# A change to a kernel

A Trainium2 kernel in raw Bass. Each change is traced through the code before it is run; then its result is given, and at the end why.

## The inputs

From the reference program:

~~~python
D_MODEL = 1024
BATCH = 1
SEQ = 512
DEPTH = 2
GRID_W = 64
CTX_LEN = 256
N_MIXERS = 4
KIND_POOL = 0
KIND_CONV = 1
KIND_MLA = 2
KIND_DIFF = 3
ATTN_KINDS = (KIND_MLA, KIND_DIFF)
Q_BLOCK = 128
ROPE_BASE = 10000.0
NORM_EPS = 1e-6
D_FF = 4 * D_MODEL
POOL_WINDOWS = (2, 4, 8, 16)
POOL_GROUP = D_MODEL // len(POOL_WINDOWS)
CONV_WIDTH = 3
MLA_HEADS = D_MODEL // 128
MLA_NOPE = 128
MLA_ROPE = 64
MLA_V = 128
MLA_Q_LORA = 3 * D_MODEL // 8
MLA_KV_LORA = D_MODEL // 4
MLA_SCALE = (MLA_NOPE + MLA_ROPE) ** -0.5
DIFF_HEADS = D_MODEL // 128
DIFF_HEAD_DIM = D_MODEL // (2 * DIFF_HEADS)
DIFF_SCALE = DIFF_HEAD_DIM ** -0.5
kernel_name = "hybrid_interleaved_diffusion_trunk"
_drawn_inputs = setup_inputs
def setup_inputs(seed: int = 0) -> dict:
    key = jax.random.key(seed)
    k = jax.random.split(key, 24)
    def nrm(i, shape, scale):
        return jax.random.normal(k[i], shape, jnp.float32) * scale
    n_pool = len(range(KIND_POOL, DEPTH, N_MIXERS))
    n_conv = len(range(KIND_CONV, DEPTH, N_MIXERS))
    n_mla = len(range(KIND_MLA, DEPTH, N_MIXERS))
    n_diff = len(range(KIND_DIFF, DEPTH, N_MIXERS))
    D = D_MODEL
    return dict(
        x=nrm(0, (BATCH, SEQ, D), 1.0),
        c=nrm(1, (BATCH, D), 1.0),
        ctx=nrm(2, (BATCH, CTX_LEN, D), 1.0),
        c_ctx=nrm(3, (D,), 1.0),
        ada_w=nrm(4, (DEPTH, D, 6 * D), 0.5 * D ** -0.5),
        ada_b=nrm(5, (DEPTH, 6 * D), 0.02),
        norm_g=1.0 + nrm(6, (DEPTH, 4, D), 0.05),
        ffn_w1=nrm(7, (DEPTH, D, D_FF), D ** -0.5),
        ffn_w2=nrm(8, (DEPTH, D_FF, D), D_FF ** -0.5),
        pool_w=nrm(9, (n_pool, len(POOL_WINDOWS), POOL_GROUP, POOL_GROUP), POOL_GROUP ** -0.5),
        pool_scale=1.0 + nrm(10, (n_pool, D), 0.1),
        conv_in_w=nrm(11, (n_conv, D, 3 * D), D ** -0.5),
        conv_w=nrm(12, (n_conv, CONV_WIDTH, D), CONV_WIDTH ** -0.5),
        conv_out_w=nrm(13, (n_conv, D, D), D ** -0.5),
        mla_w_down=nrm(14, (n_mla, D, MLA_Q_LORA + MLA_KV_LORA + MLA_ROPE), D ** -0.5),
        mla_g_q=1.0 + nrm(15, (n_mla, MLA_Q_LORA), 0.05),
        mla_g_kv=1.0 + nrm(16, (n_mla, MLA_KV_LORA), 0.05),
        mla_w_uq=nrm(17, (n_mla, MLA_Q_LORA, MLA_HEADS * (MLA_NOPE + MLA_ROPE)), MLA_Q_LORA ** -0.5),
        mla_w_ukv=nrm(18, (n_mla, MLA_KV_LORA, MLA_HEADS * (MLA_NOPE + MLA_V)), MLA_KV_LORA ** -0.5),
        mla_w_o=nrm(19, (n_mla, MLA_HEADS * MLA_V, D), (MLA_HEADS * MLA_V) ** -0.5),
        diff_w_qkv=nrm(20, (n_diff, D, 3 * D), D ** -0.5),
        diff_lambda=nrm(21, (n_diff, 4, DIFF_HEAD_DIM), 0.1),
        diff_g_subln=1.0 + nrm(22, (n_diff, 2 * DIFF_HEAD_DIM), 0.05),
        diff_w_o=nrm(23, (n_diff, D, D), D ** -0.5),
    )
def setup_inputs(seed=0):
    import zlib
    import numpy as np
    out = dict(_drawn_inputs(seed))
    spreads = {}
    factors = {}
    for name, (base, spread) in spreads.items():
        noise = np.random.default_rng([zlib.crc32(name.encode()), seed]).standard_normal(out[name].shape)
        drawn = base * np.exp(spread * noise) if base else spread * noise
        out[name] = __import__('jax').numpy.asarray(drawn.astype(out[name].dtype))
    for name, factor in factors.items():
        out[name] = (out[name] * factor).astype(out[name].dtype)
    return out
~~~

## The kernel

This version passes the check below. Parts that the changes do not touch are left out, as marked.

~~~python
from contextlib import ExitStack
import concourse.bass as bass
from concourse import mybir
F32 = mybir.dt.float32
F32R = mybir.dt.float32r
ALU = mybir.AluOpType
ACT = mybir.ActivationFunctionType
P = 128
D = 1024
NC = D // P
T = 512
NT = T // P
H = D // 2
Q = D // 4
# ... lines 15 to 19 left out
BAND_CHUNK = 2 * BAND_GROUP
BAND = P + WINDOWS[-1]
PAD = WINDOWS[BAND_GROUP - 1] // 2
# ... lines 23 to 41 stand in the diff
PRE_GATE, PRE_F = 8, 12
SUMS = [(2 * c, 2 * c + 1) for c in range(4)] + [(PRE_GATE + c,) for c in range(4)] + [(PRE_F + 2 * c, PRE_F + 2 * c + 1) for c in range(4)]
# ... lines 44 to 59 stand in the diff
            return stack.enter_context(nc.sbuf_tensor(name, shape, dt))
        def sem(name):
            return ctx.enter_context(nc.semaphore(name))
        xs = sb("xs", [P, NT, D])
        y = sb("y", [P, NT * D])
        in_hi = sb("in_hi", [P, NC, T], F32R)
        in_lo = sb("in_lo", [P, NC, T], F32R)
# ... lines 67 to 72 stand in the diff
        with ExitStack() as early:
            sb("pool_unit", [P, 2 * UK * UN], F32, early)
# ... lines 75 to 79 left out
            pool_row = sb("pool_row", [P, D], F32, early)
        w_parts = sb("w_parts", [P, W_SLOTS, 2, UK * UN], F32R)
# ... lines 82 to 87 stand in the diff
        g_four = sb("g_four", [P, Q])
        work = sb("work", [P, 2, T])
# ... lines 90 to 98 left out
        ones = sb("ones", [P, P])
# ... lines 100 to 103 left out
        ps = ctx.enter_context(nc.psum_tensor("ps", [P, 8, T], F32))
        rows_dram = nc.dram_tensor("rows_dram", (len(LATER_SEGS), D), F32, kind="Internal").ap()
        y_feat = y[:, :].rearrange("p (n t) -> p n t", n=NC)
        y_tok = y[:, :].rearrange("p (j d) -> p j d", j=NT)
# ... lines 108 to 114 left out
        junk = work
        SH, TMP, SH_F, TMP_F, A, A_F, A_BY_W = (mod[:, i, :] for i in range(7))
# ... lines 117 to 122 stand in the diff
        g_in = sem("g_in")
        ones_ready, ident_zero, ident_ready, eps_ready, picks_step = sem("ones_ready"), sem("ident_zero"), sem("ident_ready"), sem("eps_ready"), sem("picks_step")
        zero_ready, wide_zero, gate_g_zero, gate_g_in = sem("zero_ready"), sem("wide_zero"), sem("gate_g_zero"), sem("gate_g_in")
# ... lines 126 to 138 left out
        x1_new, x1_sq, x1_rms, x1_rcp, x1_norm = sem("x1_new"), sem("x1_sq"), sem("x1_rms"), sem("x1_rcp"), sem("x1_norm")
        x1_turned, xt_copied, f_made, f_hi, f_lo = sem("x1_turned"), sem("xt_copied"), sem("f_made"), sem("f_hi"), sem("f_lo")
        ada_used, sum_zero, row_summed, row_made, row_out = sem("ada_used"), sem("sum_zero"), sem("row_summed"), sem("row_made"), sem("row_out")
# ... lines 142 to 147 stand in the diff
        c_copied, cu_ready, cu_pad = sem("c_copied"), sem("cu_ready"), sem("cu_pad")
# ... lines 149 to 163 stand in the diff
            slot = (raw[:, 1, :], ada_raw[:, 0:2, :].rearrange("p a d -> p (a d)"),
                    ada_sum[:, :, :].rearrange("p a d -> p (a d)"), mod_rows[:, :, :].rearrange("p a d -> p (a d)"),
                    y[:, 0:2 * D], y[:, 2 * D:4 * D], raw[:, 0, :],
                    win[:, 0:4, :].rearrange("p a t -> p (a t)"), win[:, 4:8, :].rearrange("p a t -> p (a t)"))[PRE_SLOTS[i]]
            return slot.rearrange("p (k n) -> p k n", k=NC)
        def pre_value(i):
# ... lines 170 to 175 stand in the diff
            return 4 <= n < 8
        def cols_value(n):
            return n + 1 if n < 4 else 4 if n < 8 else n - 3
        def quarter(n):
            return slice(n * Q, (n + 1) * Q)
        def pool_banks(g):
            return ps[:, 0:2, :].rearrange("p a (t n) -> p (a t) n", n=Q)
        def window_bank(n):
# ... lines 184 to 196 stand in the diff
            elif u == 2:
# ... lines 198 to 212 stand in the diff
            return slice(t * P, (t + n) * P)
# ... lines 214 to 225 left out
        def wait_pos(eng, s, value):
            if value > 0:
                eng.wait_ge(s, value)
# ... lines 229 to 239 left out
        def _(sp):
# ... lines 241 to 271 left out
            def load(u):
# ... lines 273 to 280 left out
                elif CONV_U <= u < OUT_U:
# ... lines 282 to 288 left out
                    else:
                        n = (g // 3) * UN
                        sp.dma_start(raw_cols(u), w_rows(rows[:, n:n + UN])).then_inc(done, 16)
                elif OUT_U <= u < FFN_U[1]:
                    g, kk = (u - OUT_U) // 2, (u - OUT_U) % 2
# ... lines 294 to 300 stand in the diff
                        kk, n = j % 2, j // 2
                    if j < 4:
                        src = ffn_w1[layer, kk * UK * P:(kk + 1) * UK * P, q * QF + n * UN:q * QF + (n + 1) * UN]
# ... lines 304 to 309 stand in the diff
            for i in range(2, 10):
# ... lines 311 to 314 left out
            load(2)
            for i in range(PRE_F + 6, len(PRE)):
# ... lines 317 to 323 stand in the diff
            for t in range(NT):
                for i, h in enumerate((1, 0)):
                    sp.wait_ge(x_new, 2 * NT + 2 * t + i + 1)
                    sp.dma_start(out[0, toks(t), half(h)], xs[:, t, half(h)]).then_inc(out_done, 16)
# ... lines 328 to 337 stand in the diff
                n = k * UN + cols[m]
                s = u % W_SLOTS
                return three(bank(p, m)[:, tokens], w_hi[:, s, n:n + P], w_lo[:, s, n:n + P],
                             in_hi[:, chunk, tokens], in_lo[:, chunk, tokens], start, stop)
            def tok_products(u, k, t, p, chunk, start, stop):
                s = u % W_SLOTS
                return three(bank(p, t), mid_hi[:, chunk, toks(t)], mid_lo[:, chunk, toks(t)],
# ... lines 345 to 356 stand in the diff
                if m == 3 and u - 1 in ROW_AT:
                    pe.wait_ge(row_made, ROW_AT[u - 1] + 1)
            def feat_pair(u, p, free, cols=COLS, next_free=None):
                need_weights(u)
                for k in range(UK):
                    for m in range(4):
                        if k == 0:
                            free(m)
                            row_taken(u, m)
                        last = feat_products(u, k, m, p, k, cols, ALL, k == 0, False)
# ... lines 367 to 373 stand in the diff
                    last.then_inc(bank_done, 1)
            def first_pair(b, u, p, cols=COLS):
                for side in (0, 1):
                    tokens = toks(2 * side, 2)
                    pe.wait_ge(h_lo, tile_value(b, 2 * side + 1))
                    for kk in (0, 1):
                        need_weights(u + kk)
                        if kk == 0 or side == 0:
                            for k in range(UK):
                                for m in range(4):
# ... lines 384 to 389 left out
                                    last = feat_products(u + kk, k, m, p, kk * UK + k, cols, tokens,
                                                         kk == 0 and k == 0, kk == 1 and k == UK - 1)
                            if side == 1:
                                last.then_inc(unit_done, 1)
                        else:
                            for m in range(4):
# ... lines 396 to 417 stand in the diff
                    pe.wait_ge(h_lo, tile_value(b, 0 if t == 1 else 1))
# ... lines 419 to 432 stand in the diff
                p0, p1 = LAST_PAIRS[b]
                need_weights(u)
# ... lines 435 to 444 left out
                for t in range(NT):
# ... lines 446 to 457 left out
                    for k in range(UK):
                        if b < 3 and (t, k) == (NT - 1, 0):
# ... lines 460 to 486 stand in the diff
                pe.wait_ge(pre_in[PRE_SLOTS[i]], pre_value(i))
                n = sums_of(i)
                first, last = i == SUMS[n][0], i == SUMS[n][-1]
# ... lines 490 to 684 left out
            last_pairs(2, OUT_U, lambda h, t: conv_free(6 + h, t), lambda k: pe.wait_ge(g_lo, k + 1))
            ffn(1)
# ... lines 687 to 712 stand in the diff
# ... lines 713 to 735 left out
            def boundary(b):
# ... lines 737 to 755 left out
# ... lines 756 to 771 stand in the diff
# ... lines 772 to 905 left out
        def _(dve):
# ... lines 907 to 909 left out
            def add_ada(i):
# ... lines 911 to 914 left out
# ... lines 915 to 936 stand in the diff
                nc.vector.tensor_tensor(y_tok[:, t, half(h)], y_half(b, t, h), gate_row[:, half(h)], ALU.mult).then_inc(v_ready, 1)
            def free_banks(b, t):
                for h in range(2):
# ... lines 940 to 946 stand in the diff
# ... lines 947 to 975 left out
            def boundary(b):
# ... lines 977 to 986 left out
# ... lines 987 to 993 stand in the diff
# ... lines 994 to 996 left out
# ... lines 997 to 1003 stand in the diff
# ... lines 1004 to 1011 left out
            def finish_row(s):
# ... lines 1013 to 1019 stand in the diff
                    dve.wait_ge(g_in, 64 * (1 + sum(z not in (SHIFT_M, SHIFT_F) for _, z in LATER_SEGS[:s])))
                    if seg in (GATE_M, GATE_F):
# ... lines 1022 to 1025 left out
            def step(u):
                if u not in FIRST_UNITS:
                    split_lo(u + 2)
                for i, at in enumerate(LATER_AT):
                    if at == u:
                        add_ada(i)
# ... lines 1032 to 1047 stand in the diff
            nc.vector.reciprocal(silu_t[:, 2, :], silu_t[:, 1, :]).then_inc(silu_step, 1)
# ... lines 1049 to 1278 left out
            boundary(2)
# ... lines 1280 to 1291 stand in the diff
                for h in (1, 0):
# ... lines 1293 to 1296 left out
        def _(pool):
# ... lines 1298 to 1336 left out
            clear_sum(1)
# ... lines 1338 to 1343 stand in the diff
                pool.wait_ge(row_summed, s + 1)
                if s + 2 < len(LATER_SEGS):
                    clear_sum(s + 2)
                pool.wait_ge(row_made, s + 1)
                pool.dma_start(rows_dram[s].rearrange("(j n) -> j n", j=4), fin[0:P:32, :]).then_inc(row_out, 16)
                if seg not in (SHIFT_M, SHIFT_F):
                    gs[0] += 1
# ... lines 1351 to 1356 stand in the diff
                    pool.dma_start(gate_row[:, :], rows_dram[s:s + 1, :].to_broadcast([P, D])).then_inc(gate_in, 16)
                elif seg in (SCALE_M, SCALE_F):
                    wait_pos(pool, h_scaled, NT * b)
                    pool.dma_start(a_row, rows_dram[s:s + 1, :].to_broadcast([P, D])).then_inc(a_in, 16)
                else:
# ... lines 1362 to 1369 stand in the diff
# ... lines 1370 to 1382 left out
~~~

## The check

Each version is built for the chip and then run in the instruction-level simulator with its race detector on. The run must end, and the outputs must be finite and agree with the reference within bounds. A version can fail by a data race, a semaphore race, a deadlock, NaN or inf, wrong values, a read of memory that it has not written, or a refusal by the build. The simulator fills memory that was never written with NaN and refuses most reads of bytes that still belong to an earlier tile.

## Change 1, to the kernel above

~~~diff
--- before.py
+++ after.py
@@ -23,19 +23,31 @@
 UK, UN = 4, 512
 QUARTERS = 4
 QF = FF // QUARTERS
-Q_UNITS = 8
+SEVEN = 7
+SEVEN_QUARTERS = QUARTERS - 1
+FFN_UNITS = SEVEN_QUARTERS * (4 + SEVEN) + 8
 POOL_U = 0
-FFN_U = (1, 1 + 4 * Q_UNITS + 16)
-CONV_U = 1 + 4 * Q_UNITS
+CONV_U = 1 + FFN_UNITS
 OUT_U = CONV_U + 12
-UNITS = FFN_U[1] + 4 * Q_UNITS
+FFN_U = (1, OUT_U + 4)
+UNITS = FFN_U[1] + FFN_UNITS
 RAW_SLOTS, W_SLOTS = 2, 3
 CV_GROUPS = (0, 1, 3, 4)
 CV_COLS = (0, 256, 128, 384)
 FIRST_UNITS = (FFN_U[0], CONV_U, FFN_U[1])
-FFN_P = (0, 24)
-CONV_P, OUT_P = 16, 22
-LAST_PAIRS = {1: (FFN_P[0] + 14, FFN_P[0] + 15), 2: (OUT_P, OUT_P + 1), 3: (FFN_P[1] + 14, FFN_P[1] + 15)}
+FFN_PAIRS = 2 * SEVEN_QUARTERS + 4
+CONV_P, OUT_P = FFN_PAIRS, FFN_PAIRS + 6
+FFN_P = (0, OUT_P + 2)
+LAST_PAIRS = {1: (FFN_P[0] + FFN_PAIRS - 2, FFN_P[0] + FFN_PAIRS - 1), 2: (OUT_P, OUT_P + 1),
+              3: (FFN_P[1] + FFN_PAIRS - 2, FFN_P[1] + FFN_PAIRS - 1)}
+A11, A12, R, Q_, N, S, A22 = range(SEVEN)
+CHAIN = ("x", "z", "y", "y", "x", "x", "x")
+CHAIN_BEFORE = (None, None, None, R, A11, N, S)
+TARGET = ((0, 0, 1), (0, 0, 1), (1, 1, -1), (0, 1, -1), (0, 1, -1), (1, 1, -1), (1, 0, 1))
+TARGET_NEW = (A11, R, Q_, A22)
+PART = ((0, 0, False), (1, 0, False), (0, 1, True), (1, 1, False), (1, 1, True), (0, 1, True), (1, 0, True))
+READ = ((A11, 0), (A11, 1), (A12, 0), (A12, 1), (R, 0), (R, 1), (N, 0), (Q_, 0), (Q_, 1), (N, 1), (S, 0), (S, 1), (A22, 0), (A22, 1))
+FFN_READS = SEVEN_QUARTERS * len(READ) + 2 * NT
 SHIFT_M, SCALE_M, GATE_M, SHIFT_F, SCALE_F, GATE_F = range(6)
 PRE = ([(s, c) for c in range(4) for s in (SCALE_M, SHIFT_M)] + [(GATE_M, c) for c in range(4)]
        + [(s, c) for c in range(4) for s in (SCALE_F, SHIFT_F)])
@@ -44,16 +56,29 @@
 PRE_SLOTS = (4, 5, 0, 1, 2, 3, 6, 0, 1, 2, 3, 6, 7, 8, 1, 2, 3, 7, 8, 2)
 LATER_SEGS = ((0, GATE_F), (1, SCALE_M), (1, SHIFT_M), (1, GATE_M), (1, SCALE_F), (1, SHIFT_F), (1, GATE_F))
 ADA_SLOTS = 3
-LATER_AT = [4 + i for i in range(24)] + [28, 28, 29, 29, 30, 30, 35, 35] + [36 + i // 2 for i in range(16)] + [52 + i for i in range(8)]
+QUARTER_U = 4 + SEVEN
+LATER_AT = ([FFN_U[0] + at for at in (2, 2, 3, 3)] + [FFN_U[0] + QUARTER_U + at for at in (0, 1, 1, 2)]
+            + [FFN_U[0] + QUARTER_U + 3] * 2 + [FFN_U[0] + 2 * QUARTER_U + at for at in (0, 0, 1, 1, 2, 2)]
+            + [FFN_U[0] + 2 * QUARTER_U + 3] * 2 + [FFN_U[0] + 3 * QUARTER_U + at for at in (0, 0, 1, 1, 2, 2)]
+            + [FFN_U[0] + 3 * QUARTER_U + at for at in (3, 3, 4, 4, 5, 5)] + [CONV_U + 2] * 2
+            + [CONV_U + 3 + i // 2 for i in range(16)]
+            + [FFN_U[1] + at for at in (2, 2, 3, 3)] + [FFN_U[1] + QUARTER_U + at for at in (0, 1, 1, 2)])
 ROW_AT_UNIT = [LATER_AT[NC * s + NC - 1] + 1 for s in range(len(LATER_SEGS))]
 ROW_AT = {LATER_AT[NC * s + NC - 1] + 1: s for s in range(len(LATER_SEGS))}
 V_SHIFT, V_SCALE, V_FSHIFT, V_FSCALE, V_G, V_FG, V_CONV, V_END = 0, 8, 16, 24, 32, 40, 48, 72
 ADA_BANK = 2
 TURN_AT = (6, 10)
 BANKS = ((0, 1, 4, 5), (2, 3, 6, 7))
+def quarter_of(p):
+    layer = 0 if p < CONV_P else 1
+    at = p - FFN_P[layer]
+    q = min(at // 2, SEVEN_QUARTERS)
+    return layer, q, at - 2 * q
 def banks(p):
-    first = 0 if p < CONV_P or p >= FFN_P[1] else 1
-    return BANKS[first if p % 2 == 0 else 1 - first]
+    if CONV_P <= p < FFN_P[1]:
+        return BANKS[(p - CONV_P) % 2]
+    layer, q, at = quarter_of(p)
+    return BANKS[(layer + q + at) % 2]
 def trunk(nc, x, c, ada_w, ada_b, norm_g, ffn_w1, ffn_w2, pool_w, pool_scale, conv_in_w, conv_w, conv_out_w, out):
     with ExitStack() as ctx:
         def sb(name, shape, dt=F32, stack=ctx):
@@ -67,6 +92,12 @@
         with ExitStack() as early:
             xn_tok = sb("xn_tok", [P, NT * D], F32, early)
             win = sb("win", [P, NC, T], F32, early)
+        with ExitStack() as early:
+            ops_hi = sb("ops_hi", [P, 4, UK, 2 * P], F32R, early)
+            ops_sum = sb("ops_sum", [P, 4, UK, 2 * P], F32, early)
+        with ExitStack() as early:
+            sb("under_ops", [P, 4, UK, 2 * P], F32R, early)
+            ops_lo = sb("ops_lo", [P, 4, UK, 2 * P], F32R, early)
         mid_hi = sb("mid_hi", [P, NC, T], F32R)
         mid_lo = sb("mid_lo", [P, NC, T], F32R)
         raw = sb("raw", [P, RAW_SLOTS, UK * UN])
@@ -82,6 +113,12 @@
         w_hi, w_lo = w_parts[:, :, 0, :], w_parts[:, :, 1, :]
         ada_raw = sb("ada_raw", [P, ADA_SLOTS, D])
         ada_sum = sb("ada_sum", [P, 2, D])
+        with ExitStack() as early:
+            sb("under_s", [P, UK, 2 * P], F32, early)
+            s_sum = sb("s_sum", [P, UK, 2 * P], F32, early)
+        with ExitStack() as early:
+            r_hi = sb("r_hi", [P, UK, 2 * P], F32R, early)
+            s_lo = sb("s_lo", [P, UK, 2 * P], F32R, early)
         mod_rows = sb("mod_rows", [P, 2, D])
         gate_row = sb("gate_row", [P, D])
         fin = sb("fin", [P, Q])
@@ -117,6 +154,7 @@
         c_in, vec_in, row_in, gate_row_in, out_done = sem("c_in"), sem("vec_in"), sem("row_in"), sem("gate_row_in"), sem("out_done")
         x_in = [sem(f"x_in{j}") for j in range(NT)]
         raw_in = [sem(f"raw_in{s}") for s in range(RAW_SLOTS)]
+        part_in = [sem(f"part_in{s}") for s in range(RAW_SLOTS)]
         pre_in = [sem(f"pre_in{s}") for s in range(9)]
         ada_in = [sem(f"ada_in{s}") for s in range(ADA_SLOTS)]
         bias_in = [sem(f"bias_in{s}") for s in range(2)]
@@ -142,6 +180,7 @@
         gate_in, a_in, sh_in = sem("gate_in"), sem("a_in"), sem("sh_in")
         w_hi_ready, w_lo_ready, unit_done, bank_done = sem("w_hi_ready"), sem("w_lo_ready"), sem("unit_done"), sem("bank_done")
         relu_done, hid_hi, hid_sq, hid_lo = sem("relu_done"), sem("hid_hi"), sem("hid_sq"), sem("hid_lo")
+        op_made, op_sum, op_hi, op_lo = sem("op_made"), sem("op_sum"), sem("op_hi"), sem("op_lo")
         y_sum, y_sq, y_eps, y_rms, y_rcp = sem("y_sum"), sem("y_sq"), sem("y_eps"), sem("y_rms"), sem("y_rcp")
         v_ready, x_new, x_sq, x_rms, x_rcp = sem("v_ready"), sem("x_new"), sem("x_sq"), sem("x_rms"), sem("x_rcp")
         h_scaled, h_full, h_turned, h_hi, h_lo = sem("h_scaled"), sem("h_full"), sem("h_turned"), sem("h_hi"), sem("h_lo")
@@ -149,15 +188,29 @@
         z_mid, z_left, z_ready = sem("z_mid"), sem("z_left"), sem("z_ready")
         gated, g_hi, g_lo = sem("gated"), sem("g_hi"), sem("g_lo")
         block = ctx.enter_context(nc.Block())
+        def added(u):
+            return seven_of(u) is not None and PART[seven_of(u)[2]][2]
+        def wait_raw(eng, u):
+            slot = u % RAW_SLOTS
+            if added(u):
+                eng.wait_ge(part_in[slot], 16 * sum(added(v) for v in range(slot, u + 1, RAW_SLOTS)))
+            else:
+                eng.wait_ge(raw_in[slot], raw_value(u))
         def raw_value(u):
             n = 0
             for v in range(u % RAW_SLOTS, u + 1, RAW_SLOTS):
+                if added(v):
+                    continue
                 n += 32 if CONV_U <= v < OUT_U and (v - CONV_U) // 2 in CV_GROUPS else 16
             return n
         def raw_cols(u, cols=slice(0, UN)):
             return raw[:, u % RAW_SLOTS, :].rearrange("p (k n) -> p k n", k=UK)[:, :, cols]
         def w_rows(w):
             return w.rearrange("(k p) n -> p k n", p=P)
+        def seven_part(u):
+            layer, q, s = seven_of(u)
+            kk, h, _ = PART[s]
+            return w_rows(ffn_w2[layer, q * QF + kk * UK * P:q * QF + (kk + 1) * UK * P, h * UN:(h + 1) * UN])
         def ada_rows(layer):
             return ada_w[layer].rearrange("(p k) n -> p k n", k=NC)
         def pre_slot(i):
@@ -170,6 +223,9 @@
             return 16 * PRE_SLOTS[:i + 1].count(PRE_SLOTS[i])
         def sums_of(i):
             return next(n for n, pair in enumerate(SUMS) if i in pair)
+        def row_bank(s):
+            p, _ = pair_of(ROW_AT_UNIT[s])
+            return bank(p + 1 if CONV_P <= p < FFN_P[1] else p - 1, 3)
         def sums_bank(n):
             return ADA_BANK + n % 2
         def is_gate(n):
@@ -184,13 +240,46 @@
             return (6, 7, 4, 5)[n - BAND_CHUNK]
         def bank(p, m):
             return ps[:, banks(p)[m], :]
+        def stage(layer, q):
+            return layer * SEVEN_QUARTERS + q
+        def done_before(p):
+            if CONV_P <= p < FFN_P[1]:
+                stages = SEVEN_QUARTERS
+            else:
+                layer, q, _ = quarter_of(p)
+                stages = stage(layer, q)
+            return 4 * p + 2 * SEVEN * stages
         def done_value(p, m):
             for first, second in LAST_PAIRS.values():
                 if p == first:
-                    return 4 * first + 2 * m + 1
+                    return done_before(first) + 2 * m + 1
                 if p == second:
-                    return 4 * first + 2 * m + 2
-            return 4 * p + m + 1
+                    return done_before(first) + 2 * m + 2
+            return done_before(p) + m + 1
+        def first_pair_of(layer, q):
+            return FFN_P[layer] + 2 * q
+        def quarter_unit(layer, q):
+            return FFN_U[layer] + q * QUARTER_U
+        def seven_done(layer, q, s, t):
+            return done_before(first_pair_of(layer, q)) + 8 + 2 * s + t + 1
+        def seven_of(u):
+            for layer in (0, 1):
+                q, j = divmod(u - FFN_U[layer], QUARTER_U)
+                if 0 <= q < SEVEN_QUARTERS and j >= 4:
+                    return layer, q, j - 4
+            return None
+        def pair_of(u):
+            if CONV_U <= u < FFN_U[1]:
+                return CONV_P + (u - CONV_U) // 2, (u - CONV_U) % 2
+            layer = 0 if u < CONV_U else 1
+            q = min((u - FFN_U[layer]) // QUARTER_U, SEVEN_QUARTERS)
+            j = u - quarter_unit(layer, q)
+            return first_pair_of(layer, q) + j // 2, j % 2
+        def seven_bank(layer, q, s, t):
+            p = first_pair_of(layer, q)
+            if CHAIN[s] == "y":
+                return ps[:, banks(p + 1)[t], :]
+            return ps[:, banks(p)[t if CHAIN[s] == "x" else 2 + t], :]
         def wait_unit(eng, u):
             if u == POOL_U:
                 eng.wait_ge(pool_done, GROUPS)
@@ -198,15 +287,33 @@
                 eng.wait_ge(unit_done, 2)
             elif u == 3:
                 eng.wait_ge(bank_done, done_value(0, 3))
-            elif (u - 1) % 2 == 0:
-                eng.wait_ge(unit_done, (u - 1) // 2 + 1)
+            elif seven_of(u):
+                eng.wait_ge(bank_done, seven_done(*seven_of(u), 1))
             else:
-                eng.wait_ge(bank_done, done_value((u - 1) // 2, 3))
+                p, second = pair_of(u)
+                if second:
+                    eng.wait_ge(bank_done, done_value(p, 3))
+                else:
+                    eng.wait_ge(unit_done, p + 1)
         def hid(layer, q, n):
             return (layer * QUARTERS + q) * NC + n
-        def y_value(layer, q, h, t):
-            first = (layer * QUARTERS + q) * 2 * NT
-            return first + (2 * t + h if q == QUARTERS - 1 else h * NT + t) + 1
+        def made(layer, q, n):
+            return stage(layer, q) * NC + n + 1
+        def last_hid(layer, n):
+            return layer * NC + n
+        def op_value(layer, q, s):
+            return stage(layer, q) * SEVEN + s + 1
+        def sum_value(layer, q, s):
+            return stage(layer, q) * 4 + (S, R, N, Q_).index(s) + 1
+        def read_value(layer, q, s, t):
+            return layer * FFN_READS + q * len(READ) + READ.index((s, t)) + 1
+        def y_value(layer, h, t):
+            return layer * FFN_READS + SEVEN_QUARTERS * len(READ) + 2 * t + h + 1
+        a11, a21, a12, a22 = (ops_sum[:, i] for i in range(4))
+        n_sum, r_sum, q_sum = a11, a21, a12
+        HI = (ops_hi[:, 0], ops_hi[:, 2], r_hi[:, :, :], ops_hi[:, 1], ops_hi[:, 0], ops_hi[:, 2], ops_hi[:, 3])
+        LO = (ops_hi[:, 1], ops_hi[:, 3], ops_lo[:, 1], ops_lo[:, 2], ops_lo[:, 0], s_lo[:, :, :], ops_lo[:, 3])
+        FULL = (a11, a12, r_sum, q_sum, n_sum, s_sum[:, :, :], a22)
         def half(h):
             return slice(h * H, (h + 1) * H)
         def toks(t, n=1):
@@ -294,7 +401,8 @@
                     sp.dma_start(raw_cols(u), w_rows(conv_out_w[0, kk * UK * P:(kk + 1) * UK * P, g * UN:(g + 1) * UN])).then_inc(done, 16)
                 else:
                     layer = 0 if u < CONV_U else 1
-                    q, j = (u - FFN_U[layer]) // Q_UNITS, (u - FFN_U[layer]) % Q_UNITS
+                    q = min((u - FFN_U[layer]) // QUARTER_U, SEVEN_QUARTERS)
+                    j = u - quarter_unit(layer, q)
                     if layer == 0 and q == 0 and j < 4:
                         kk, n = j // 2, j % 2
                     else:
@@ -304,6 +412,9 @@
                     else:
                         src = ffn_w2[layer, q * QF + kk * UK * P:q * QF + (kk + 1) * UK * P, (n - 2) * UN:(n - 1) * UN]
                     sp.dma_start(raw_cols(u), w_rows(src)).then_inc(done, 16)
+            def load_seven(u):
+                sp.wait_ge(w_lo_ready, u - 1)
+                sp.dma_start(raw_cols(u), seven_part(u)).then_inc(raw_in[u % RAW_SLOTS], 16)
             for i in range(0, 2):
                 load_pre(i)
             load(POOL_U)
@@ -317,7 +428,10 @@
                 load_pre(i)
             load(3)
             for u in range(4, UNITS):
-                load(u)
+                if not seven_of(u):
+                    load(u)
+                elif not added(u):
+                    load_seven(u)
                 for i, at in enumerate(LATER_AT):
                     if u == at + (2 if LATER_AT.count(at) == 2 else 1):
                         load_ada(i)
@@ -328,10 +442,10 @@
             sp.wait_ge(out_done, 16 * 2 * NT)
         @block.tensor
         def _(pe):
-            def three(o, hi, lo, b_hi, b_lo, start, stop):
-                nc.tensor.matmul(o, hi, b_hi, start=start, stop=False)
-                nc.tensor.matmul(o, hi, b_lo, start=False, stop=False)
-                return nc.tensor.matmul(o, lo, b_hi, start=False, stop=stop)
+            def three(o, hi, lo, b_hi, b_lo, start, stop, on=False):
+                nc.tensor.matmul(o, hi, b_hi, start=start, stop=False, skip_group_check=on)
+                nc.tensor.matmul(o, hi, b_lo, start=False, stop=False, skip_group_check=on)
+                return nc.tensor.matmul(o, lo, b_hi, start=False, stop=stop, skip_group_check=on)
             def need_weights(u):
                 pe.wait_ge(w_lo_ready, u + 1)
             def feat_products(u, k, m, p, chunk, cols, tokens, start, stop):
@@ -345,12 +459,12 @@
                              w_hi[:, s, k * UN:(k + 1) * UN], w_lo[:, s, k * UN:(k + 1) * UN], start, stop)
             COLS = tuple(m * P for m in range(4))
             ALL = slice(0, T)
-            def sum_row(u, p, free):
+            def sum_row(u, free):
                 s = ROW_AT[u]
                 pe.wait_ge(ada_used, NC * (s + 1))
                 free(3)
                 for j in range(4):
-                    mm = nc.tensor.matmul(bank(p + 1, 3)[32 * j:32 * (j + 1), 0:Q], ones[:, 0:32], ada_sum[:, s % 2, quarter(j)],
+                    mm = nc.tensor.matmul(row_bank(s)[32 * j:32 * (j + 1), 0:Q], ones[:, 0:32], ada_sum[:, s % 2, quarter(j)],
                                           start=True, stop=True)
                 mm.then_inc(row_summed, 1)
             def row_taken(u, m):
@@ -367,7 +481,7 @@
                 last.then_inc(unit_done, 1)
                 need_weights(u + 1)
                 if u + 1 in ROW_AT:
-                    sum_row(u + 1, p, next_free)
+                    sum_row(u + 1, next_free)
                 for m in range(4):
                     for k in range(UK):
                         last = feat_products(u + 1, k, m, p, UK + k, cols, ALL, False, k == UK - 1)
@@ -396,22 +510,6 @@
                                 for k in range(UK):
                                     last = feat_products(u + 1, k, m, p, UK + k, cols, tokens, False, k == UK - 1)
                                 last.then_inc(bank_done, 1)
-            def tok_pair(u, p, free, need):
-                need_weights(u)
-                for k in range(UK):
-                    need(k)
-                    for t in range(NT):
-                        if k == 0:
-                            free(t)
-                            row_taken(u, t)
-                        last = tok_products(u, k, t, p, k, k == 0, False)
-                last.then_inc(unit_done, 1)
-                need_weights(u + 1)
-                need(2 * UK - 1)
-                for t in range(NT):
-                    for k in range(UK):
-                        last = tok_products(u + 1, k, t, p, UK + k, False, k == UK - 1)
-                    last.then_inc(bank_done, 1)
             def turn_tokens(b, t):
                 pe.wait_ge(h_full, tile_value(b, t))
                 if t in (1, 3):
@@ -419,14 +517,14 @@
                 elif b == 2:
                     pe.wait_ge(v_ready, half_value(b, 0, t + 1))
                 else:
-                    pe.wait_ge(y_sum, y_value(b // 2, QUARTERS - 1, 0, t + 1))
+                    pe.wait_ge(y_sum, y_value(b // 2, 0, t + 1))
                 at = turn_bank(b, t)
                 for n in range(NC):
                     tr = nc.tensor.transpose(ps[:, at + n // 4, (n % 4) * P:(n % 4 + 1) * P], y_tok[:, t, n * P:(n + 1) * P], ident[:, :])
                 tr.then_inc(h_turned, 1)
             def first_free(b, m):
                 if b == 1:
-                    pe.wait_ge(y_sum, y_value(0, QUARTERS - 1, 1, m))
+                    pe.wait_ge(y_sum, y_value(0, 1, m))
                 else:
                     pe.wait_ge(v_ready, half_value(b, 1, m))
             def last_pairs(b, u, free, need):
@@ -460,27 +558,48 @@
                             turn_tokens(b, 1)
                         last = tok_products(u + 3, k, t, p1, UK + k, False, k == UK - 1)
                     last.then_inc(bank_done, 1)
+            def seven_products(layer, q):
+                for s in range(SEVEN):
+                    u = quarter_unit(layer, q) + 4 + s
+                    need_weights(u)
+                    pe.wait_ge(op_lo, op_value(layer, q, s))
+                    for t in range(2):
+                        if CHAIN_BEFORE[s] is not None:
+                            pe.wait_ge(y_sum, read_value(layer, q, CHAIN_BEFORE[s], t))
+                        else:
+                            pe.wait_ge(relu_done, hid(layer, q, {A11: 0, A12: 2, R: 4}[s] + t) + 1)
+                        if (s, t) == (A12, 1):
+                            row_taken(quarter_unit(layer, q) + 4, 3)
+                        for k in range(UK):
+                            last = three(seven_bank(layer, q, s, t), HI[s][:, k, toks(t)], LO[s][:, k, toks(t)],
+                                         w_hi[:, u % W_SLOTS, k * UN:(k + 1) * UN], w_lo[:, u % W_SLOTS, k * UN:(k + 1) * UN],
+                                         CHAIN_BEFORE[s] is None and k == 0, k == UK - 1, CHAIN_BEFORE[s] is not None)
+                        last.then_inc(bank_done, 1)
             def ffn(layer):
-                u0, p0, b = FFN_U[layer], FFN_P[layer], 2 * layer
+                b = 2 * layer
                 for q in range(QUARTERS):
-                    u, p = u0 + q * Q_UNITS, p0 + q * 4
-                    def summed(h):
-                        return lambda t: q and pe.wait_ge(y_sum, y_value(layer, q - 1, h, t))
+                    u, p = quarter_unit(layer, q), first_pair_of(layer, q)
+                    def first_read(m):
+                        if m < 2:
+                            pe.wait_ge(y_sum, read_value(layer, q - 1, Q_, m))
+                        else:
+                            pe.wait_ge(relu_done, hid(layer, q - 1, 4 + m) + 1)
+                    def second_read(m):
+                        pe.wait_ge(y_sum, read_value(layer, q - 1, A22 if m < 2 else A12, m % 2))
                     def taken(k):
                         return lambda t: pe.wait_ge(relu_done, hid(layer, q, 4 * k + t) + 1)
                     def need(k):
-                        pe.wait_ge(hid_lo, hid(layer, q, k) + 1)
+                        pe.wait_ge(hid_lo, last_hid(layer, k) + 1)
                     if layer == 0 and q == 0:
                         start_pairs()
                     elif q == 0:
                         first_pair(b, u, p)
                         feat_pair(u + 2, p + 1, lambda m: None)
                     else:
-                        feat_pair(u, p, summed(0))
-                        feat_pair(u + 2, p + 1, summed(1), next_free=taken(0))
-                    if q < QUARTERS - 1:
-                        tok_pair(u + 4, p + 2, taken(0), need)
-                        tok_pair(u + 6, p + 3, taken(1), need)
+                        feat_pair(u, p, first_read)
+                        feat_pair(u + 2, p + 1, second_read, next_free=taken(0))
+                    if q < SEVEN_QUARTERS:
+                        seven_products(layer, q)
                     else:
                         last_pairs(b + 1, u + 4, lambda h, t: taken(h)(t), need)
             def add_up(i):
@@ -687,26 +806,57 @@
         @block.scalar
         def _(act):
             def split_hi(u):
-                act.wait_ge(raw_in[u % RAW_SLOTS], raw_value(u))
+                wait_raw(act, u)
                 if u >= W_SLOTS:
                     wait_unit(act, u - W_SLOTS)
                 nc.scalar.activation(w_hi[:, u % W_SLOTS, :], raw[:, u % RAW_SLOTS, :], ACT.Copy).then_inc(w_hi_ready, 1)
             def hidden(layer, q, k):
-                p = FFN_P[layer] + q * 4 + k
+                p = first_pair_of(layer, q) + k
                 for m in range(4):
                     n = 4 * k + m
                     i = hid(layer, q, n)
                     act.wait_ge(bank_done, done_value(p, m))
-                    wait_pos(act, hid_lo, i - 1)
-                    nc.scalar.activation(work[:, n % 2, :], bank(p, m), ACT.Relu).then_inc(relu_done, 1)
-                    act.wait_ge(relu_done, i + 1)
-                    nc.scalar.activation(mid_hi[:, n, :], work[:, n % 2, :], ACT.Square).then_inc(hid_hi, 1)
+                    if q < SEVEN_QUARTERS:
+                        wait_pos(act, op_made, made(layer, q, n) - 2)
+                        nc.scalar.activation(work[:, n % 2, :], bank(p, m), ACT.Relu).then_inc(relu_done, 1)
+                        act.wait_ge(relu_done, i + 1)
+                        nc.scalar.activation(ops_sum[:, 2 * k:2 * k + 2, m, :], work[:, n % 2, :].rearrange("p (i t) -> p i t", i=2), ACT.Square).then_inc(op_made, 1)
+                    else:
+                        wait_pos(act, hid_lo, last_hid(layer, n) - 1)
+                        nc.scalar.activation(work[:, n % 2, :], bank(p, m), ACT.Relu).then_inc(relu_done, 1)
+                        act.wait_ge(relu_done, i + 1)
+                        nc.scalar.activation(mid_hi[:, n, :], work[:, n % 2, :], ACT.Square).then_inc(hid_hi, 1)
+            def operand_hi(layer, q, s):
+                if s == A11:
+                    act.wait_ge(op_made, made(layer, q, 3))
+                elif s in (A12, A22):
+                    act.wait_ge(op_made, made(layer, q, 7))
+                else:
+                    act.wait_ge(op_sum, sum_value(layer, q, s))
+                if s in (Q_, N):
+                    act.wait_ge(bank_done, seven_done(layer, q, A11, 1))
+                elif s in (S, A22):
+                    act.wait_ge(bank_done, seven_done(layer, q, A12, 1))
+                nc.scalar.activation(HI[s], FULL[s], ACT.Copy).then_inc(op_hi, 1)
+            def seven_hi(layer, q):
+                u = quarter_unit(layer, q) + 4
+                operand_hi(layer, q, A12)
+                operand_hi(layer, q, R)
+                split_hi(u + 2)
+                split_hi(u + 3)
+                operand_hi(layer, q, Q_)
+                operand_hi(layer, q, N)
+                split_hi(u + 4)
+                operand_hi(layer, q, S)
+                operand_hi(layer, q, A22)
+                for s in range(5, SEVEN + 2):
+                    split_hi(u + s)
             def y_squares(b, h, t):
                 v = half_value(b, h, t)
                 if b == 2:
                     act.wait_ge(bank_done, done_value(LAST_PAIRS[b][h], t))
                 else:
-                    act.wait_ge(y_sum, y_value(b // 2, QUARTERS - 1, h, t))
+                    act.wait_ge(y_sum, y_value(b // 2, h, t))
                 wait_pos(act, y_sq, v - 1)
                 wait_pos(act, x_sq, min((b - 1) * NT + t, 2 * NT))
                 nc.scalar.activation(junk[:, 0, :], y_half(b, t, h), ACT.Square, accum_out=stat(b, t, h)).then_inc(y_sq, 1)
@@ -756,16 +906,17 @@
                 tokens_hi(b, 3)
                 split_hi(u + 2)
             def ffn(layer):
-                u0 = FFN_U[layer]
                 for q in range(QUARTERS):
-                    for j in range(Q_UNITS):
-                        u = u0 + q * Q_UNITS + j
-                        if q == QUARTERS - 1 and j >= 6:
-                            break
-                        if u > u0:
-                            split_hi(u + 2)
+                    u = quarter_unit(layer, q)
+                    for j in range(4 if q < SEVEN_QUARTERS else 6):
+                        if q > 0 or j > 0:
+                            split_hi(u + j + 2)
                         if j in (1, 3):
                             hidden(layer, q, j // 2)
+                        if j == 1 and q < SEVEN_QUARTERS:
+                            operand_hi(layer, q, A11)
+                    if q < SEVEN_QUARTERS:
+                        seven_hi(layer, q)
             act.wait_ge(c_in, 16)
             nc.scalar.activation(silu_t[:, 0, :], c_col[:, :], ACT.Exp, scale=-1.0).then_inc(exp_ready, 1)
             act.wait_ge(eps_ready, 1)
@@ -915,22 +1066,84 @@
                 wait_pos(dve, ada_used, i)
                 nc.vector.scalar_tensor_tensor(out=ada_sum[:, s % 2, :], in0=ada_raw[:, i % ADA_SLOTS, :], scalar=silu_t[:, 3, k:k + 1],
                                                in1=ada_sum[:, s % 2, :], op0=ALU.mult, op1=ALU.add).then_inc(ada_used, 1)
-            def hidden(layer, q, k):
+            def hidden(layer, k):
                 for m in range(4):
                     n = 4 * k + m
-                    i = hid(layer, q, n)
+                    i = last_hid(layer, n)
                     dve.wait_ge(hid_hi, i + 1)
                     nc.vector.tensor_tensor(work[:, n % 2, :], work[:, n % 2, :], work[:, n % 2, :], ALU.mult).then_inc(hid_sq, 1)
                     dve.wait_ge(hid_sq, i + 1)
                     nc.vector.tensor_tensor(mid_lo[:, n, :], work[:, n % 2, :], mid_hi[:, n, :].bitcast(F32), ALU.subtract).then_inc(hid_lo, 1)
-            def add_y(layer, q, h, t):
-                p = FFN_P[layer] + q * 4 + 2 + h
+            def operand_sum(layer, q, s):
+                i = sum_value(layer, q, s)
+                if s == S:
+                    dve.wait_ge(op_made, made(layer, q, 3))
+                    nc.vector.tensor_tensor(s_sum[:, :, :], a11, a21, ALU.subtract).then_inc(op_sum, 1)
+                elif s == R:
+                    dve.wait_ge(op_made, made(layer, q, 7))
+                    dve.wait_ge(op_sum, i - 1)
+                    nc.vector.tensor_tensor(r_sum, a22, a21, ALU.subtract).then_inc(op_sum, 1)
+                elif s == N:
+                    dve.wait_ge(op_lo, op_value(layer, q, A11))
+                    dve.wait_ge(op_sum, i - 1)
+                    nc.vector.scalar_tensor_tensor(out=n_sum, in0=a11, scalar=-1.0, in1=r_sum, op0=ALU.mult, op1=ALU.subtract).then_inc(op_sum, 1)
+                else:
+                    dve.wait_ge(op_lo, op_value(layer, q, A12))
+                    dve.wait_ge(op_sum, i - 1)
+                    nc.vector.scalar_tensor_tensor(out=q_sum, in0=n_sum, scalar=-1.0, in1=a12, op0=ALU.mult, op1=ALU.subtract).then_inc(op_sum, 1)
+            def operand_lo(layer, q, s):
+                dve.wait_ge(op_hi, op_value(layer, q, s))
+                nc.vector.tensor_tensor(LO[s], FULL[s], HI[s].bitcast(F32), ALU.subtract).then_inc(op_lo, 1)
+            def read_seven(layer, q, s, t):
+                dve.wait_ge(bank_done, seven_done(layer, q, s, t))
+                i, h, sign = TARGET[s]
+                src, to = seven_bank(layer, q, s, t), y_tok[:, 2 * i + t, half(h)]
+                if q == 0 and s in TARGET_NEW:
+                    if sign > 0:
+                        nc.vector.tensor_copy(to, src).then_inc(y_sum, 1)
+                    else:
+                        nc.vector.tensor_scalar(to, src, -1.0, None, ALU.mult).then_inc(y_sum, 1)
+                else:
+                    before = {A11: (q - 1, A12), A12: (q, A11), R: (q - 1, S), Q_: (q - 1, N), N: (q, Q_), S: (q, R), A22: (q - 1, A22)}[s]
+                    dve.wait_ge(y_sum, read_value(layer, *before, t))
+                    nc.vector.tensor_tensor(to, to, src, ALU.add if sign > 0 else ALU.subtract).then_inc(y_sum, 1)
+            def seven(layer, q):
+                u = quarter_unit(layer, q) + 4
+                operand_sum(layer, q, R)
+                operand_lo(layer, q, A12)
+                operand_sum(layer, q, N)
+                operand_sum(layer, q, Q_)
+                step(u)
+                operand_lo(layer, q, R)
+                read_seven(layer, q, A11, 0)
+                read_seven(layer, q, A11, 1)
+                step(u + 1)
+                operand_lo(layer, q, Q_)
+                read_seven(layer, q, A12, 0)
+                read_seven(layer, q, A12, 1)
+                step(u + 2)
+                operand_lo(layer, q, N)
+                read_seven(layer, q, R, 0)
+                read_seven(layer, q, R, 1)
+                step(u + 3)
+                operand_lo(layer, q, S)
+                read_seven(layer, q, N, 0)
+                read_seven(layer, q, Q_, 0)
+                read_seven(layer, q, Q_, 1)
+                step(u + 4)
+                read_seven(layer, q, N, 1)
+                operand_lo(layer, q, A22)
+                read_seven(layer, q, S, 0)
+                step(u + 5)
+                read_seven(layer, q, S, 1)
+                step(u + 6)
+                read_seven(layer, q, A22, 0)
+                read_seven(layer, q, A22, 1)
+            def add_y(layer, h, t):
+                p = LAST_PAIRS[2 * layer + 1][h]
                 dve.wait_ge(bank_done, done_value(p, t))
-                if q == 0:
-                    nc.vector.tensor_copy(y_tok[:, t, half(h)], bank(p, t)).then_inc(y_sum, 1)
-                else:
-                    dve.wait_ge(y_sum, y_value(layer, q - 1, h, t))
-                    nc.vector.tensor_tensor(y_tok[:, t, half(h)], y_tok[:, t, half(h)], bank(p, t), ALU.add).then_inc(y_sum, 1)
+                dve.wait_ge(y_sum, read_value(layer, SEVEN_QUARTERS - 1, A22, 1))
+                nc.vector.tensor_tensor(y_tok[:, t, half(h)], y_tok[:, t, half(h)], bank(p, t), ALU.add).then_inc(y_sum, 1)
             def make_v(b, h, t):
                 dve.wait_ge(y_sq, half_value(b, h, t))
                 dve.wait_ge(gate_in, 16 * b)
@@ -940,7 +1153,7 @@
                     if b == 2:
                         make_v(b, h, t)
                     else:
-                        add_y(b // 2, QUARTERS - 1, h, t)
+                        add_y(b // 2, h, t)
             def weigh(b, t):
                 if b != 2:
                     for h in range(2):
@@ -987,7 +1200,7 @@
                 finish_y(b, 2)
                 new_x(b, 2)
                 if b != 2:
-                    add_y(b // 2, QUARTERS - 1, 0, 3)
+                    add_y(b // 2, 0, 3)
                 split_lo(u)
                 tokens_lo(b, 1)
                 if b == 2:
@@ -997,7 +1210,7 @@
                     split_lo(u + 1)
                     new_x(b, 3)
                 else:
-                    add_y(b // 2, QUARTERS - 1, 1, 3)
+                    add_y(b // 2, 1, 3)
                     make_v(b, 0, 3)
                     split_lo(u + 1)
                     make_v(b, 1, 3)
@@ -1013,7 +1226,7 @@
                 _, seg = LATER_SEGS[s]
                 dve.wait_ge(row_summed, s + 1)
                 wait_pos(dve, row_out, 16 * s)
-                src = bank((ROW_AT_UNIT[s] - 1) // 2 + 1, 3)[:, 0:Q]
+                src = row_bank(s)[:, 0:Q]
                 if seg in (SHIFT_M, SHIFT_F):
                     op = nc.vector.tensor_copy(fin[:, :], src)
                 else:
@@ -1032,16 +1245,17 @@
                 if u in ROW_AT:
                     finish_row(ROW_AT[u])
             def ffn(layer):
-                for q in range(QUARTERS):
-                    for j in range(Q_UNITS):
-                        if q == QUARTERS - 1 and j >= 6:
-                            break
-                        step(FFN_U[layer] + q * Q_UNITS + j)
-                        if j in (1, 3):
-                            hidden(layer, q, j // 2)
-                        if j in (5, 7) and q < QUARTERS - 1:
-                            for t in range(NT):
-                                add_y(layer, q, j // 2 - 2, t)
+                for q in range(SEVEN_QUARTERS):
+                    for j in range(4):
+                        step(quarter_unit(layer, q) + j)
+                        if j == 1:
+                            operand_lo(layer, q, A11)
+                            operand_sum(layer, q, S)
+                    seven(layer, q)
+                for j in range(6):
+                    step(quarter_unit(layer, SEVEN_QUARTERS) + j)
+                    if j in (1, 3):
+                        hidden(layer, j // 2)
             dve.wait_ge(exp_ready, 1)
             nc.vector.tensor_scalar(silu_t[:, 1, :], silu_t[:, 0, :], 1.0, None, ALU.add).then_inc(silu_step, 1)
             dve.wait_ge(silu_step, 1)
@@ -1280,12 +1494,12 @@
             ffn(1)
             for t in range(NT):
                 for h in range(2):
-                    add_y(1, QUARTERS - 1, h, t)
+                    add_y(1, h, t)
                     if h == 0:
                         make_v(3, 0, t)
                     else:
                         dve.wait_ge(gate_in, 16 * 3)
-                        dve.wait_ge(y_sum, y_value(1, QUARTERS - 1, 1, t))
+                        dve.wait_ge(y_sum, y_value(1, 1, t))
                         wait_pos(dve, x_new, 2 * NT + 2 * t)
                         nc.vector.tensor_tensor(work[:, 1, :], y_tok[:, t, half(1)], gate_row[:, half(1)], ALU.mult).then_inc(v_ready, 1)
                 y_recip(3, t)
@@ -1338,6 +1552,13 @@
             pool.wait_ge(ada_turned, len(SUMS))
             nc.gpsimd.memset(cu[:, :, 0:1], 0.0)
             nc.gpsimd.memset(cu[:, :, T + 1:T + 2], 0.0).then_inc(cu_pad, 1)
+            def add_part(u):
+                pool.wait_ge(w_lo_ready, u - 1)
+                pool.dma_start(raw_cols(u), seven_part(u), accum_op=ALU.add).then_inc(part_in[u % RAW_SLOTS], 16)
+            def add_parts(layer, q):
+                for s in range(SEVEN):
+                    if added(quarter_unit(layer, q) + 4 + s):
+                        add_part(quarter_unit(layer, q) + 4 + s)
             WEIGHTED = [(layer, {SCALE_M: 0, GATE_M: 1, SCALE_F: 2, GATE_F: 3}[seg]) for layer, seg in LATER_SEGS if seg not in (SHIFT_M, SHIFT_F)]
             def send_row(s):
                 layer, seg = LATER_SEGS[s]
@@ -1351,6 +1572,8 @@
                     if gs[0] < len(WEIGHTED):
                         next_g(*WEIGHTED[gs[0]])
                 pool.wait_ge(row_out, 16 * (s + 1))
+            def spread_row(s):
+                seg = LATER_SEGS[s][1]
                 b = (0, 0, 0, 1, 1, 1, 2)[s]
                 if seg in (GATE_M, GATE_F):
                     wait_pos(pool, v_ready, 2 * NT * b)
@@ -1362,8 +1585,23 @@
                     wait_pos(pool, h_full, NT * b)
                     pool.dma_start(sh_row, rows_dram[s:s + 1, :].to_broadcast([P, D])).then_inc(sh_in, 16)
             next_g(*WEIGHTED[0])
-            for s in range(len(LATER_SEGS)):
+            add_parts(0, 0)
+            send_row(0)
+            spread_row(0)
+            add_parts(0, 1)
+            send_row(1)
+            add_parts(0, 2)
+            send_row(2)
+            spread_row(1)
+            spread_row(2)
+            for s in (3, 4, 5):
                 send_row(s)
+                spread_row(s)
+            add_parts(1, 0)
+            send_row(6)
+            spread_row(6)
+            add_parts(1, 1)
+            add_parts(1, 2)
 _INS = ['x', 'c', 'ada_w', 'ada_b', 'norm_g', 'ffn_w1', 'ffn_w2', 'pool_w', 'pool_scale', 'conv_in_w', 'conv_w', 'conv_out_w']
 def kernel(**inputs):
     import numpy as _np
~~~

### Trace

1. Hunks in order.
- Constants: 11-unit quarters (4 + 7), `FFN_UNITS = 41`, `CONV_U = 42`, `OUT_U = 54`, `FFN_U = (1, 58)`; tables `CHAIN`, `TARGET`, `PART`, `READ`.
- `LATER_AT` and `banks(p)` rewritten.
- Buffers: `ops_hi`, `ops_sum`, `ops_lo` over `mid_hi`/`mid_lo`; `s_sum`, `r_hi`, `s_lo` over `mod_rows`.
- Semaphores: `part_in`, `op_made`, `op_sum`, `op_hi`, `op_lo`.
- Helpers: `wait_raw`, `row_bank`, `done_value`, `seven_done`, `read_value`, `y_value`, `HI/LO/FULL`.
- SP: `load_seven`. PE: `tok_pair` removed, `seven_products` added. ACT: `hidden`, `operand_hi`, `seven_hi`. DVE: `operand_sum`, `operand_lo`, `read_seven`, `seven`, `add_y`. Pool: accumulating `add_part`; `send_row` split from `spread_row`.

2. Algebra. `hidden` writes `ops_sum[:, 2 * k:2 * k + 2, m, :]`, so index 2k+i gives A11, A21, A12, A22 = 0, 1, 2, 3, matching the unpacking. S = A11−A21, R = A22−A21, N = −A11−R, Q = −N−A12. Raw slots accumulate: B11, B21, B11+B12, B22, B11+B12+B22, B12+B22, all four. For C12 = −(P_R+P_Q) − (P_A11+P_N): B11 coefficient −(R+A11+N) = 0; B12 gives −(R+N) = A11; B22 gives −(Q+N) = A12. C22 and C21 close the same way. The formula is right.

3. Space. `ops_hi` and `ops_sum` are 4·4·256·4 = 16 KiB each, the size of `mid_hi` and `mid_lo`; `s_sum` with its 4 KiB pad is 8 KiB, the size of `mod_rows`. There is no growth.

4. Do the aliased operands clobber each other? `ops_lo[i]` sits on `ops_sum[i]`, so R, Q, N and A22 get their low part in place. N's sum overwrites a11: it waits `op_lo` of A11, which followed `op_hi` of A11, and the S sum is covered by `op_sum`, i−1. Q's sum over a12 waits `op_lo` of A12. `HI[Q_]` and `HI[N]` overwrite A11's parts behind `seven_done(layer, q, A11, 1)`; S and A22 wait for A12. These close by the printed waits.

5. Banks. For layer 0, q = 0, p = 0: x is `banks(0)[0:2]`, z `banks(0)[2:4]`, y `banks(1)[0:2]`. PE waits relu 0+t, 2+t, 4+t before A11, A12, R. At q = 1, `banks(2)` equals `banks(1)`; `first_read` waits Q's read for m < 2 and relu 4+m otherwise. `second_read` waits A22 and A12. Row banks: `ROW_AT_UNIT[0] = 15`, pair 3, `row_bank = bank(2, 3)`; A12, t = 1 takes it after `row_taken`. Closed.

6. Accumulating parts. Is a part added before its base is consumed? `pool.wait_ge(w_lo_ready, u - 1)` means unit u−2, in the same slot, has been split, and that split followed the base's `raw_in`. The DMA is issued from Pool, where the Trainium skill's DMA page places accumulation. That page also warns that an accumulate may lose writes made beside it, so the earlier access must have completed; this wait gives that. Closed.

7. DVE reading order against `read_value`. Layer 0, q = 0. `READ` gives semaphore values: (A11,0)=1, (A11,1)=2, (A12,0)=3, (A12,1)=4, (R,0)=5, (R,1)=6, (N,0)=7, (Q_,0)=8, (Q_,1)=9, (N,1)=10. `seven` runs the same order:
`read_seven(layer, q, N, 0)`
`read_seven(layer, q, Q_, 0)`
`read_seven(layer, q, Q_, 1)`
then, after `step(u + 4)`, `read_seven(layer, q, N, 1)`.
So the counting order is consistent. What does each wait for inside?

8. Does every `before` lie earlier on the queue? A11, R, Q_ and A22 are in `TARGET_NEW` at q = 0 and have no such wait. A12,t waits for A11,t: values 1 and 2, before 3 and 4. N,t takes the else branch, with `N: (q, Q_)`, and runs
`dve.wait_ge(y_sum, read_value(layer, *before, t))`.
For t = 0 that is `y_sum >= 8`. The increments ahead of it on DVE are A11, A12 and R, so `y_sum` is 6. Value 8 needs (N,0) itself to give 7 and (Q_,0) to give 8, and (Q_,0) stands after (N,0) on the same queue. For t = 1 the wait is 9 while (N,1) is tenth, which would be fine. Only t = 0 is inverted.

9. Can another engine raise `y_sum`? The printed increments are in `read_seven` and `add_y`, both vector instructions. `add_y` first runs at q = 3, later on the same engine. Left-out lines could hold another increment only by breaking the numbering that `read_value` and `y_value` use. The Trainium skill describes VectorE's queue as strict FIFO, so a later copy cannot overtake the wait. DVE stops at (N,0).

10. Does DVE reach that point? Before it come `step(u + 3)` and `operand_lo(S)`. `step(u + 3)` splits `u + 5` (part S), whose DMA needs part Q_ split by `step(u + 1)`, and whose weight slot needs R's products, ready once `op_lo` of R and relu 4 and 5 are done. `op_hi` of S needs `split_hi(u + 4)`, whose part N is added once part R is split by `step(u)`. PE needs only `y_sum` 5 and 6 for Q and 1 and 2 for N. Nothing blocks sooner, so bank N,0 becomes done and DVE then waits on 8.

11. What stops with it? PE's S product, t = 0, waits for read (N,0) = 7, which never comes; ACT and Pool run dry behind w_lo_ready and bank_done.

12. Weighing. The operand lifetimes, banks, weight sums and algebra traced close, and no earlier race or refusal was found. Certain on every schedule is the self-wait: `read_seven(layer, q, N, 0)` waits for the increment of the Q_ read queued right behind it. The forecast is a hang in the first quarter of layer 0.

Verdict before the run: it deadlocks (chance of passing: 3 in 100).

### Result

The version deadlocked.

~~~text
DeadlockException: Deadlock detected!
simulate(): machine quiescent with 45 timeline(s) still parked — deadlock:
  core 0 I-124: parked on SemWait { wait: SyncWait { sync_type: semaphore, id: 196, ant_name: Some("w_lo_ready"), wait_mode: sem_ge_imm, wait_value: Some(12), wait_reg: None }, receive_overhead_ns: 0 }
  core 0 I-1265: parked on SemWait { wait: SyncWait { sync_type: semaphore, id: 207, ant_name: Some("y_sum"), wait_mode: sem_ge_imm, wait_value: Some(7), wait_reg: None }, receive_overhead_ns: 29 }
~~~

## Trying a fix

Steps 8 and 11: the excerpt shows `y_sum` 7, the S product's wait for (N,0), and `w_lo_ready` 12, unit 11's split in `step(9)` behind it; the other 43 lines are cut. Both Q_ reads must precede N,0 in `READ` and `seven`; dropping the wait would unorder the accumulation.

~~~diff
--- before.py
+++ after.py
@@ -47,5 +47,5 @@
 TARGET_NEW = (A11, R, Q_, A22)
 PART = ((0, 0, False), (1, 0, False), (0, 1, True), (1, 1, False), (1, 1, True), (0, 1, True), (1, 0, True))
-READ = ((A11, 0), (A11, 1), (A12, 0), (A12, 1), (R, 0), (R, 1), (N, 0), (Q_, 0), (Q_, 1), (N, 1), (S, 0), (S, 1), (A22, 0), (A22, 1))
+READ = ((A11, 0), (A11, 1), (A12, 0), (A12, 1), (R, 0), (R, 1), (Q_, 0), (Q_, 1), (N, 0), (N, 1), (S, 0), (S, 1), (A22, 0), (A22, 1))
 FFN_READS = SEVEN_QUARTERS * len(READ) + 2 * NT
 SHIFT_M, SCALE_M, GATE_M, SHIFT_F, SCALE_F, GATE_F = range(6)
@@ -1128,7 +1128,7 @@
                 step(u + 3)
                 operand_lo(layer, q, S)
-                read_seven(layer, q, N, 0)
                 read_seven(layer, q, Q_, 0)
                 read_seven(layer, q, Q_, 1)
+                read_seven(layer, q, N, 0)
                 step(u + 4)
                 read_seven(layer, q, N, 1)
~~~

Q_ reads now count 7 and 8, N reads 9 and 10. N waits for 7 and 8, already issued, and PE makes Q_ before N, so neither wait points forward. S waits for 9 and 10, and `step(u + 4)` needs only Q_ products and part S split. Totals stay 14 per quarter, and no space is added. The remaining risk is a race hidden by the early hang, such as the in-place low parts or the accumulating loads. Chance of passing: 83 in 100.

The patched version passed the check.

The passing run confirms the order; the patched version was not run on a chip. It cures the fault, keeping wait and change. "Both Q_ reads must precede N,0" is false: only (Q_,0) must, with `READ` numbered in the same order. `step(u + 4)` does not need "only Q_ products and part S split": A22's load waits for part N's split, and ACT's earlier operand work counts. Neither hunk was tested alone.

## Why change 1 failed

A semaphore wait at the head of an in-order queue can be met only by increments issued ahead of it or by another engine. The order comes from the Trainium skill's statement that VectorE's queue is strict FIFO, the values from the code's counts. Before the change, `add_y` waited for `y_value(layer, q - 1, h, t)`, a read of the previous quarter that already stood ahead on the queue. A chip would hang as well (not run).

The trace in hindsight. The forecast of a hang in the first quarter of layer 0 was right. Steps 8 and 10 decided it, and step 11 foretold PE's park before the S product. Its clause that Pool runs dry behind `w_lo_ready` and `bank_done` is false: `add_part(11)` needs only `w_lo_ready` 10, which `step(7)` gives, so Pool goes on to `send_row(0)` and stops at `pool.wait_ge(row_summed, s + 1)`, because PE never reaches unit 15. Step 9 excluded other `y_sum` increments partly by argument about left-out lines; the result agrees. The two printed lines fit step 10's account of how far Vector got but alone do not settle it. The patched version shares the traced algebra, aliases and accumulating loads, which the check accepts; for a chip they remain not run.

To carry over. When instructions on one in-order queue wait for each other through a single counted semaphore, compare each wait's value with the increments queued ahead of it and those that other engines can still make; a numbering table that agrees with the issue order does not show that each prerequisite is issued first.
